# A change to a kernel

A Trainium2 kernel in raw Bass. Each change is traced through the code before it is run; then its result is given, and at the end why.

## The inputs

From the reference program:

~~~python
D_MODEL = 1024
BATCH = 1
SEQ = 512
DEPTH = 1
CHUNK = 64
HEAD_DIM = 64
SWA_Q_HEADS = 8
SWA_KV_HEADS = 2
SWA_WINDOW = 128
SWA_WIN_CHUNKS = SWA_WINDOW // CHUNK
FOX_HEADS = 8
FOX_BLOCK = 128
MEM_LEN = 256
MEM_HEADS = 4
MEM_HEAD_DIM = D_MODEL // MEM_HEADS
D_FF = 2816
N_BRANCH = 2
ROPE_THETA = 10000.0
LN_EPS = 1e-5
NEG_INF = -1e30
ALPHA = (2.0 * DEPTH) ** 0.25
BETA = (8.0 * DEPTH) ** -0.25
SWA_Q = SWA_Q_HEADS * HEAD_DIM
SWA_KV = SWA_KV_HEADS * HEAD_DIM
FOX_W = FOX_HEADS * HEAD_DIM
IN_SIZES = (SWA_Q, SWA_KV, SWA_KV, FOX_W, FOX_W, FOX_W, FOX_HEADS, N_BRANCH * D_MODEL)
kernel_name = "hybrid_swa_sink_fox_macaron_deepnorm_layer"
~~~

The reference program's inputs, by name, type and shape:

~~~text
x: float32 [1, 512, 1024]
mem: float32 [1, 256, 1024]
ffn1_w_gate: float32 [1, 1024, 2816]
ffn1_w_up: float32 [1, 1024, 2816]
ffn1_w_down: float32 [1, 2816, 1024]
ln1_g: float32 [1, 1024]
ln1_b: float32 [1, 1024]
mix_w_in: float32 [1, 1024, 4360]
mix_b_gate: float32 [1, 2, 1024]
mix_b_forget: float32 [1, 8]
swa_sinks: float32 [1, 8]
mix_w_branch_swa: float32 [1, 512, 1024]
mix_w_branch_fox: float32 [1, 512, 1024]
mix_w_out: float32 [1, 1024, 1024]
ln2_g: float32 [1, 1024]
ln2_b: float32 [1, 1024]
mem_w_q: float32 [1, 1024, 1024]
mem_w_k: float32 [1, 1024, 1024]
mem_w_v: float32 [1, 1024, 1024]
mem_w_o: float32 [1, 1024, 1024]
ln3_g: float32 [1, 1024]
ln3_b: float32 [1, 1024]
ffn2_w_gate: float32 [1, 1024, 2816]
ffn2_w_up: float32 [1, 1024, 2816]
ffn2_w_down: float32 [1, 2816, 1024]
ln4_g: float32 [1, 1024]
ln4_b: float32 [1, 1024]
~~~

## The kernel

This version passes the check below. Parts that the changes do not touch are left out, as marked.

~~~python
from contextlib import ExitStack
import concourse.bass as bass
from concourse import mybir
F32 = mybir.dt.float32
F32R = mybir.dt.float32r
BF16 = mybir.dt.bfloat16
ACT = mybir.ActivationFunctionType
ALU = mybir.AluOpType
AX = mybir.AxisListType
P = 128
D = 1024
SEQ = 512
TB = SEQ // P
KC = D // P
HALF = 512
HD = 64
SWA_HEADS, SWA_KV, FOX_HEADS = 8, 2, 8
WINDOW = 256
CHUNK = 64
MEM = 256
# ... lines 21 to 39 left out
U_MK = U_FFN1 + 6 * FF_PAIRS
U_F = U_MK + KC
# ... lines 42 to 49 left out
U_OUT = U_G1 + 12
U_MV = U_OUT + KC
# ... lines 52 to 58 left out
T_X3 = T_X2 + 2 * TB
FOX_COPIES = P // FOX_HEADS
POOL_BLOCKS = (TB - 1, TB - 1, TB - 1, 2)
# ... lines 62 to 67 stand in the diff
O_VS = O_KS + 1
O_QS = O_VS + 1
O_QF = O_QS + 4
# ... lines 71 to 76 left out
HEADS = SWA_HEADS + FOX_HEADS
T_F, T_C, T_VS = 0, 1, 2
def fill(slot):
    first = 3 * (slot // 2) + (slot % 2)
    return range(first, first + 1 + slot % 2)
def t_uses():
    n, heads, values = T_VS + 1, [], {}
    for slot in range(HEADS + 1):
# ... lines 85 to 93 left out
T_HEAD, T_VF, T_END = t_uses()
FOX_AT = {3: (0, 512), 2: (512, 384), 0: (896, 128), 1: (1024, 256)}
FOX_T = {0: 0, 1: 512, 2: 1024, 3: 896}
SWA_T = {0: 0, 1: 256, 2: 512, 3: 768}
def fox_transposes():
    every = [(q, k, FOX_T[k] + P * (q - k)) for k in range(TB) for q in range(k, TB)]
    return [[x for x in every if x[2] // HALF == b] for b in range(3)]
def swa_transposes():
    every = [(q, k, SWA_T[k] + P * (q - k)) for k in range(TB) for q in (k, k + 1) if q < TB]
    return [[x for x in every if x[2] // HALF == b] for b in range(2)]
def program(nc, t, out, x_spill):
    ctx = ExitStack()
    with ctx:
        base = [(nc.sbuf_base + 63) // 64 * 64]
        def place(name, shape, dt, at=None):
            size = 2 if dt == BF16 else 4
            for n in shape[1:]:
                size *= n
            where = base[0] if at is None else at
            if at is None:
                base[0] += (size + 31) // 32 * 32
            return nc.alloc_sbuf_tensor_at(name, shape, dt, offset=where)
        def zone(kib):
            where = base[0]
            base[0] += kib * 1024
# ... lines 119 to 126 stand in the diff
        h_hi = place("h_hi", [P, 2, SEQ], F32R, z_r)
        h_lo = place("h_lo", [P, 2, SEQ], F32R, z_r + 4096)
        os_hi = place("os_hi", [P, 4, SEQ], F32R, z_r)
# ... lines 130 to 135 stand in the diff
        m0_lo = place("m0_lo", [P, 4, SEQ], F32R, z_r + 8192)
        m1_hi = place("m1_hi", [P, 4, SEQ], F32R, z_xh)
        m1_lo = place("m1_lo", [P, 4, SEQ], F32R, z_xl)
        om_hi = place("om_hi", [P, KC, SEQ], F32R, z_r)
        om_lo = place("om_lo", [P, KC, SEQ], F32R, z_r + 16384)
        raw = place("raw", [P, RAW, D], F32)
        z_a, z_b, z_q, z_v = zone(16), zone(16), zone(8), zone(8)
        z_p = zone(10)
        xa = place("xa", [P, TB, D], F32, z_a)
        xb = place("xb", [P, TB, D], F32, z_b)
# ... lines 146 to 149 left out
        ks_hh = place("ks_hh", [P, SWA_KV, SEQ], F32R, z_a + 8192)
        ks_ll = place("ks_ll", [P, SWA_KV, SEQ], F32R, z_a + 12288)
        kf = place("kf", [P, 4, SEQ], F32, z_b)
        q_st = place("q_st", [P, 2, SEQ], F32R, z_b + 8192)
        k_hh = place("k_hh", [P, 2, SEQ], F32R, z_b + 12288)
        z_k = zone(4)
        pm_hi = place("pm_hi", [P, 2 * HALF], F32R, z_p + 5120)
# ... lines 157 to 163 stand in the diff
        sig = place("sig", [P, 2, SEQ], F32, z_q)
        hf = place("hf", [P, 2, SEQ], F32, z_q + 4096)
        fz = place("fz", [P, SEQ], F32, z_v)
        fe = place("fe", [P, SEQ], F32, z_v + 2048)
# ... lines 168 to 174 stand in the diff
        tri_f = place("tri_f", [P, SEQ], F32, z_p + 5120)
        rot = [place(f"rot{i}", [P, SEQ], F32, at) for i, at in enumerate((z_p + 2048, z_q + 2048))]
        kraw = place("kraw", [P, SEQ], F32, z_p + 7168)
        cos_t = place("cos_t", [P, SEQ], F32, z_q + 4096)
        sin_t = place("sin_t", [P, SEQ], F32, z_q + 6144)
        z_km = zone(8)
# ... lines 181 to 187 stand in the diff
        c_lo = place("c_lo", [P, SEQ], BF16, z_p + 1024)
        c_q = place("c_q", [P, SEQ], BF16)
        c_k = place("c_k", [P, SEQ], BF16)
# ... lines 191 to 196 left out
        pick = place("pick", [P, 6, FOX_HEADS], F32)
        pick_part = place("pick_part", [P, 8], F32)
        pick_head = place("pick_head", [P, FOX_HEADS], F32)
# ... lines 200 to 215 left out
        ps = [ctx.enter_context(nc.psum_tensor(f"bank{i}", [P, HALF], F32)) for i in range(2)]
        sc = ctx.enter_context(nc.psum_tensor("banks_scores", [P, 3 * HALF], F32))
        ps += [sc[:, HALF * i:HALF * (i + 1)] for i in range(3)]
        ps += [ctx.enter_context(nc.psum_tensor(f"bank{i}", [P, HALF], F32)) for i in range(5, 8)]
        landed = [sem(f"unit_landed{i}") for i in range(RAW)]
        unit_hi = sem("unit_hi")
        unit_lo = sem("unit_lo")
        unit_used = sem("unit_used")
# ... lines 224 to 245 left out
        f_act, f_dve = sem("f_act"), sem("f_dve")
        t_full = sem("t_full")
        t_free = [sem(f"t_free{i}") for i in range(2)]
# ... lines 249 to 254 stand in the diff
        rope_sin = sem("rope_sin")
        angles_in, rope_cos, rope_done, ks_made = sem("angles_in"), sem("rope_cos"), sem("rope_done"), sem("ks_made")
        merged, merged_hi, merged_lo = sem("merged"), sem("merged_hi"), sem("merged_lo")
# ... lines 258 to 266 left out
        def rows_of(H):
            own, other = slice(HD * (H % 2), HD * (H % 2 + 1)), slice(HD * (1 - H % 2), HD * (2 - H % 2))
            return own, other
        def query_key(H):
            if H < SWA_HEADS:
                return qs[:, H // 2, :], None
            m = (H - SWA_HEADS) // 2
# ... lines 274 to 276 left out
        def t_is_out(eng, n):
            eng.wait_ge(t_free[n % 2], n // 2 + 1)
# ... lines 279 to 284 stand in the diff
            return ps[i][:, :]
        def tile_sums(f, pair, j):
# ... lines 287 to 299 left out
        def halves(n, b):
            if n == 3 and b == TB - 1:
                return slice(0, HALF), slice(HALF, D)
            return (slice(0, D),)
        def turned(i):
# ... lines 305 to 311 stand in the diff
            def load(n, src, form=None, off=None):
                dst = raw[:, n % RAW, :]
                if form == "columns":
                    dst = dst.rearrange("p (k c) -> p k c", k=KC)
                elif form == "branch":
                    dst = dst.rearrange("p (k c) -> p k c", k=4)
                elif form == "forget":
                    dst = raw[:, n % RAW, 0:KC * FOX_HEADS].rearrange("p (k c) -> p k c", k=KC)
                if off is not None:
                    sp.wait_ge(unit_lo, off + (n - RAW + 1))
                elif n >= RAW:
                    sp.wait_ge(unit_lo, n - RAW + 1)
                sp.dma_start(dst, src).then_inc(landed[n % RAW], 16)
# ... lines 325 to 387 left out
        def _(pool):
# ... lines 389 to 435 left out
            for e in range(2):
                _, other = rows_of(e)
                step(nc.gpsimd.memset(k_low[other, e, :].bitcast(F32), 0.0))
            step(nc.gpsimd.memset(pick[:, :, :], 0.0))
            nc.gpsimd.affine_select(out=pick[:, :, :], in_=pick[:, :, :], compare_op=ALU.not_equal, fill=1.0, base=0,
                                    pattern=[[-FOX_HEADS, 6], [-1, FOX_HEADS]], channel_multiplier=1).then_inc(consts, 1)
# ... lines 442 to 444 left out
            pool.wait_ge(unit_used, 1)
# ... lines 446 to 458 left out
            for h in range(FOX_HEADS):
                if h >= 2:
                    pool.wait_ge(s_full, SWA_HEADS + h - 1)
                nc.gpsimd.tensor_scalar(c_qh[:, h % 2, :], c_q[:, :], pick_head[:, h:h + 1], None, ALU.mult).then_inc(cq_made, 1)
                pool.wait_ge(cq_made, h + 1)
            pool.wait_ge(s_full, HEADS)
            for b in range(TB):
                pool.dma_start(xb[:, b, :], x_spill[b * P:(b + 1) * P, :]).then_inc(back, 16)
            pool.wait_ge(o_full, HEADS)
# ... lines 468 to 475 left out
            load_gains(4)
            layer_norm(3, xb, 1)
# ... lines 478 to 484 stand in the diff
                return pe.matmul(dst, lo, mhi, start=False, stop=stop)
            def ready(n, off=None):
                pe.wait_ge(unit_lo, n + 1 if off is None else off + (n + 1))
            def project(n, dst, acts=(xT_hi, xT_lo), width=SEQ):
                hi, lo = (r.rearrange("p (k c) -> p k c", k=KC) for r in parts(n))
                for k in range(KC):
                    mm = split_product(dst, hi[:, k, :], lo[:, k, :], acts[0][:, k, 0:width], acts[1][:, k, 0:width],
                                       k == 0, k == KC - 1)
                mm.then_inc(unit_used, 1)
            def turn(src, dst, c0):
                for c in range(4):
                    mm = pe.transpose(dst[:, c * P:(c + 1) * P], src[:, (c0 + c) * P:(c0 + c + 1) * P], ident[:, :])
                return mm
            def turn_rows(n, src):
                for e in range(2):
# ... lines 500 to 503 left out
                    turn(src, bank(xt_bank(n + e)), 4 * e).then_inc(xt_full, 1)
            def ffn(f, n0):
# ... lines 506 to 513 left out
                def half_units(n, side, part, units=range(2)):
                    toks = slice(SEQ // 2 * part, SEQ // 2 * (part + 1))
                    for m in units:
                        ready(n + m)
                        hi, lo = (r.rearrange("p (k c) -> p k c", k=KC) for r in parts(n + m))
                        for k in range(KC):
                            mm = split_product(bank(2 * side + m)[:, toks], hi[:, k, :], lo[:, k, :], xT_hi[:, k, toks],
                                               xT_lo[:, k, toks], k == 0, k == KC - 1)
                        if part == 1:
                            mm.then_inc(unit_used, 1)
# ... lines 524 to 652 left out
            def branch(n, o, b_hi, b_lo):
                ready(n)
                hi, lo = (r.rearrange("p (k c) -> p k c", k=4) for r in parts(n))
                for e in range(2):
                    proj_is_out(pe, o + e - 2)
                    cols = slice(e * P, (e + 1) * P)
                    for k in range(4):
                        mm = split_product(bank((o + e) % 2), hi[:, k, cols], lo[:, k, cols], b_hi[:, k, :], b_lo[:, k, :],
                                           k == 0, k == 3)
                    mm.then_inc(*((branch_full, 1) if e == 0 else (unit_used, 1)))
# ... lines 663 to 666 left out
            def scores(H):
# ... lines 668 to 673 left out
                if H < SWA_HEADS:
                    if H == 0:
                        pe.wait_ge(ks_split, 1)
                    for q in range(TB):
                        at = sc[:, WINDOW * q:WINDOW * (q + 1)]
                        pe.matmul(at, ident_b[:, :], (mask_s if q else mask_0)[:, :], start=True, stop=False)
                        k0 = P * max(q - 1, 0)
                        mm = logits(at[:, WINDOW - (P * (q + 1) - k0):], slice(q * P, (q + 1) * P), slice(k0, P * (q + 1)),
                                    ks_hh[:, H // 4, :], ks_ll[:, H // 4, :], True)
                else:
                    h = H - SWA_HEADS
                    pe.wait_ge(cq_made, h + 1)
                    for q in (3, 2, 0, 1):
# ... lines 687 to 689 left out
                        logits(sc[:, c0:c0 + w], tok, slice(0, w), k_hh[:, h % 2, :], k_low[:, h % 2, :], False)
                        mm = pe.matmul(sc[:, c0 + w - P:c0 + w], ident_b[:, :], mask_c[:, :], start=False, stop=True)
                mm.then_inc(s_full, 1)
            def transposed_probs(H, banks=range(2)):
                pe.wait_ge(p_done, H + 1)
                for b in banks:
                    n, blocks = head_uses(H)[b], (swa_transposes() if H < SWA_HEADS else fox_transposes())[b]
                    dst = t_bank(n)
                    for q, k, col in blocks:
                        src = p_at(H, q, k)
                        mm = pe.transpose(dst[:, col - HALF * b:col - HALF * b + P], prob[:, src:src + P], ident[:, :])
                    mm.then_inc(t_full, 1)
# ... lines 702 to 719 stand in the diff
            project_out(U_KS, O_KS)
            pe.wait_ge(f_dve, 2)
            turn(fe, t_bank(T_F), 0).then_inc(t_full, 1)
# ... lines 723 to 725 left out
            dst = t_bank(T_C)
            for k in range(TB):
                mm = pe.matmul(dst[:, k * P:], lsn[:, k, :], tri_f[:, 0:SEQ - k * P], start=k == 0, stop=k == TB - 1)
            mm.then_inc(t_full, 1)
            project_out(U_QS, O_QS)
            proj_is_out(pe, O_VS)
            turn(gate[:, 0, :], t_bank(T_VS), 0).then_inc(t_full, 1)
# ... lines 733 to 735 left out
            for H in range(HEADS):
                if H == SWA_HEADS + 1:
                    values(H - 2)
                for i, u in enumerate(fill(H % 8)):
# ... lines 740 to 743 left out
                    else:
                        pe.wait_ge(o_lo, SWA_HEADS // 2)
# ... lines 746 to 757 left out
                elif H < SWA_HEADS:
                    for u in fill(H):
                        if u >= 8:
                            proj_is_out(pe, O_VF + u - 8)
                            turn(gate[:, (u - 7) % 2, :], t_bank(T_VF[u - 8]), 0).then_inc(t_full, 1)
# ... lines 763 to 834 left out
            def mem_values(h):
                for m in range(MB):
                    pe.wait_ge(mt_free[m], h + 1)
                for e in range(2):
                    if h >= 1:
                        pe.wait_ge(om_lo_done, 2 * h + e - 1)
                    for m in range(MB):
                        c0 = 2 * P * h + P * e
                        keys = slice(HALF * m, HALF * (m + 1))
                        mm = split_product(bank(6 + e), vm_hi[:, m, c0:c0 + P], vm_lo[:, m, c0:c0 + P], pm_hi[:, keys],
                                           pm_lo[:, keys], m == 0, m == MB - 1)
                    mm.then_inc(om_full, 1)
# ... lines 847 to 873 left out
            def memory_touched(j):
                if 2 <= j < 4:
                    pe.wait_ge(exp_done, HEADS + MEM_HEADS)
# ... lines 877 to 884 left out
        def _(act):
            copy = ACT.Copy
# ... lines 887 to 898 stand in the diff
            def high(dst, src, done):
                nc.scalar.activation(dst, src, copy).then_inc(done, 1)
            def turned_high(n, dst, b):
                act.wait_ge(xt_full, n + 1)
                e = n % 2
                high(dst[:, 4 * e:4 * e + 4, b * P:(b + 1) * P], turned(xt_bank(n)), xt_hi)
# ... lines 905 to 922 left out
            def ffn(f, n0):
                chunk0 = 2 * FF_PAIRS * f
                def sigmoid(side, n, chunk, i=None):
                    if i is None:
                        act.wait_ge(unit_used, n + 1)
                        if chunk >= 2:
                            act.wait_ge(gated, chunk - 1)
                    else:
                        act.wait_ge(unit_used, i * 6 + (n + 1))
                        act.wait_ge(gated, i * 2 + (chunk - 1))
                    nc.scalar.activation(sig[:, side, :], bank(2 * side), ACT.Sigmoid).then_inc(sig_done, 1)
                def hidden_high(side, chunk, used, i=None):
                    act.wait_ge(h_full, chunk + 1 if i is None else i * 2 + (chunk + 1))
                    act.wait_ge(unit_used, used if i is None else i * 6 + used)
# ... lines 937 to 976 left out
            for m in range(KC):
                act.wait_ge(unit_used, U_MK + m + 1)
                nc.scalar.activation(km[:, m, :], bank((O_MK + m) % 2)[:, 0:MEM], copy).then_inc(proj_free[(O_MK + m) % 2], 1)
# ... lines 980 to 988 left out
            def output(n, o):
                act.wait_ge(unit_used, n + 1)
                return bank(o % 2)
            def rotary_parts(x, n, o, turn, scale):
                src, half = output(n, o), HD // 2
# ... lines 994 to 996 left out
                for first in range(0, P, HD):
                    low_half, high_half = slice(first, first + half), slice(first + half, first + HD)
                    nc.scalar.activation(rot[turn % 2][low_half, :], src[high_half, :], copy, scale=-scale)
                    ins = nc.scalar.activation(rot[turn % 2][high_half, :], src[low_half, :], copy, scale=scale)
                ins.then_inc(proj_free[o % 2], 1)
            prep(U_F + 4)
            act.wait_ge(bias_made, 2)
            nc.scalar.activation(fz[:, :], output(U_F, O_F), ACT.Identity, bias=b_f[:, 0:1]).then_inc(proj_free[O_F % 2], 1)
# ... lines 1005 to 1011 left out
            nc.scalar.activation(gate[:, 0, :], output(U_VS, O_VS), copy).then_inc(proj_free[O_VS % 2], 1)
            act.wait_ge(spilled, 16 * TB)
            act.wait_ge(rope_done, 1)
            for kv in range(SWA_KV):
# ... lines 1016 to 1031 stand in the diff
                    nc.scalar.activation(esink[:, :], ntop[:, :], ACT.Exp, bias=sinks[:, sink:sink + 1])
                for q, (c0, w) in sorted(at.items()):
# ... lines 1034 to 1043 stand in the diff
            def stack_high(H):
                own, other = rows_of(H)
                q, k = query_key(H)
                if H < SWA_HEADS:
                    act.wait_ge(rope_done, H // 2 + 2)
                elif H == SWA_HEADS:
# ... lines 1050 to 1053 left out
                ins = nc.scalar.activation(q_st[own, H % 2, :], q[own, :], copy)
                if k is not None:
                    nc.scalar.activation(k_hh[own, H % 2, :], k[own, :], copy)
                    ins = nc.scalar.activation(k_hh[other, H % 2, :], k[own, :], copy)
                ins.then_inc(stack_hi, 1)
            stack_high(0)
            at_swa = {q: (WINDOW * q, WINDOW) for q in range(TB)}
# ... lines 1061 to 1068 stand in the diff
                        if u in (1, 2):
                            act.wait_ge(rope_done, 5)
                        if u < 4:
                            nc.scalar.activation(qf[:, u, :], output(n, o), copy, scale=QK_SCALE).then_inc(proj_free[o % 2], 1)
                        elif u >= 8:
                            v = u - 8
                            act.wait_ge(t_full, (T_VF[v - 2] if v >= 2 else T_VS) + 1)
                            nc.scalar.activation(gate[:, (v + 1) % 2, :], output(n, o), copy).then_inc(proj_free[o % 2], 1)
                    else:
                        n = U_G0 + u
                        prep(n + 4)
                        if u % 3 < 2:
                            o, m = O_G0 + 4 * (u // 3) + u % 3, 2 * (u // 3) + u % 3
                            if m >= 2:
                                proj_is_out(act, o - 2)
# ... lines 1084 to 1096 stand in the diff
                    act.wait_ge(unit_used, U_G1 + 11)
                hi = (m0_hi if m < 4 else m1_hi)[:, m % 4, :]
                nc.scalar.activation(hi, part[:, m, :], copy, scale=0.5).then_inc(merged_hi, 1)
            for u in range(12):
                n = U_G1 + u
                prep(n + 4)
                if u % 3 < 2:
                    o, m = O_G1 + 4 * (u // 3) + u % 3, 2 * (u // 3) + u % 3
                    if m >= 2:
                        act.wait_ge(merged, m - 1)
                    else:
# ... lines 1108 to 1115 stand in the diff
            prep(U_OUT + 4)
            act.wait_ge(unit_used, U_G1 + 12)
            for n in range(T_MEM2, T_X2):
# ... lines 1119 to 1121 left out
            for m in range(5, KC):
                prep(U_OUT + m)
# ... lines 1124 to 1133 left out
            act.wait_ge(unit_used, U_MV + KC)
# ... lines 1135 to 1137 left out
            def query_high(c):
                h, m, o = c // 2, c % 2, O_MQ + c
                if h >= 2:
                    act.wait_ge(s_full, HEADS + h - 1)
                nc.scalar.activation(qm_hi[:, h % 2, m, :], output(U_MQ + c, o), copy, scale=MEM_SCALE).then_inc(qm_hi_done, 1)
# ... lines 1143 to 1149 left out
            for h in range(MEM_HEADS + 1):
# ... lines 1151 to 1160 left out
                if h < MEM_HEADS:
                    exponentials(HEADS + h, at_swa)
# ... lines 1163 to 1170 left out
        @block.vector
        def _(dve):
            def low(dst, src, hi, done):
# ... lines 1174 to 1180 stand in the diff
                low(dst, src, hi, unit_lo)
            def turned_low(n, hi, lo, b):
                dve.wait_ge(xt_hi, n + 1)
                e = n % 2
                at = (slice(None), slice(4 * e, 4 * e + 4), slice(b * P, (b + 1) * P))
                low(lo[at], turned(xt_bank(n)), hi[at], xt_lo)
            def scale_residual(x, blocks, turned_uses=None, done=(scaled, 1)):
                for b in blocks:
                    if turned_uses is not None:
                        dve.wait_ge(xt_full, turned_uses + 2 * b + 2)
                    nc.vector.tensor_scalar(x[:, b, :], x[:, b, :], ALPHA, None, ALU.mult).then_inc(*done)
            def add_tile(x, j, src, done):
                at = (slice(None), j // 2, slice(HALF * (j % 2), HALF * (j % 2 + 1)))
                nc.vector.tensor_tensor(x[at], x[at], src, ALU.add).then_inc(done, 1)
            def block_stats(n, x, b, done, count):
                dve.wait_ge(done, count)
                for e in range(2):
                    nc.vector.bn_stats(stats[:, b, e, :], x[:, b, HALF * e:HALF * (e + 1)]).then_inc(stats_done, 1)
# ... lines 1199 to 1214 left out
            def last_blocks(x):
# ... lines 1216 to 1222 left out
                for cols in halves(3, b):
                    nc.vector.scalar_tensor_tensor(out=x[:, b, cols], in0=x[:, b, cols], scalar=rstd[:, b:b + 1],
                                                   in1=ln_b[:, cols], op0=ALU.mult, op1=ALU.add).then_inc(last_done, 1)
# ... lines 1226 to 1318 left out
            def rotate(x, o):
# ... lines 1320 to 1326 left out
                nc.vector.tensor_tensor(x, x, buf[:, :], ALU.add).then_inc(rope_done, 1)
# ... lines 1328 to 1335 left out
            dve.wait_ge(t_full, T_F + 1)
            nc.vector.tensor_copy(lsn[:, :, :].rearrange("p k c -> p (k c)"), bank(5 + T_F % 2)).then_inc(t_free[T_F % 2], 1)
# ... lines 1338 to 1340 left out
            dve.wait_ge(t_full, T_C + 1)
# ... lines 1342 to 1344 left out
            nc.vector.tensor_tensor(fz[:, :], c, c_hi[:, :], ALU.subtract).then_inc(t_free[T_C % 2], 1)
# ... lines 1346 to 1353 left out
            for side, (first, acc, dst) in enumerate(((3, fa, c_q), (0, fb, c_k))):
                nc.vector.tensor_scalar(acc[:, :], c_hi[:, :], pick_part[:, first:first + 1], pick_part[:, 6 + side:7 + side],
                                        ALU.mult, ALU.add).then_inc(f_dve, 1)
                dve.wait_ge(f_dve, 7 + side)
                nc.vector.scalar_tensor_tensor(out=acc[:, :], in0=c_mid[:, :], scalar=pick_part[:, first + 1:first + 2],
                                               in1=acc[:, :], op0=ALU.mult, op1=ALU.add).then_inc(c_made, 1)
# ... lines 1360 to 1376 stand in the diff
                dve.wait_ge(s_full, H + 1)
                if len({w for _, w in at.values()}) == 1:
                    nc.vector.tensor_reduce(top[:, :], sc[:, 0:TB * WINDOW].rearrange("p (q k) -> p q k", q=TB), AX.X, ALU.max)\
                        .then_inc(top_done, 1)
                else:
                    for q, (c0, w) in at.items():
                        ins = nc.vector.tensor_reduce(top[:, q:q + 1], sc[:, c0:c0 + w], AX.X, ALU.max)
                    ins.then_inc(top_done, 1)
                dve.wait_ge(top_done, H + 1)
                if sink is None:
# ... lines 1387 to 1390 left out
            def normalize_probs(H, at, sink=None):
                dve.wait_ge(exp_done, H + 1)
                if sink is not None:
                    nc.vector.tensor_tensor(rsum[:, :], rsum[:, :], esink[:, :], ALU.add).then_inc(sink_added, 1)
                    dve.wait_ge(sink_added, sink + 1)
                nc.vector.reciprocal(rinv[:, :], rsum[:, :]).then_inc(inverse_done, 1)
                dve.wait_ge(inverse_done, H + 1)
# ... lines 1398 to 1408 stand in the diff
                    branches[0] += 1
                else:
                    dve.wait_ge(unit_used, n + 1)
                return bank((o + e) % 2)
            def stack_low(H):
                own, other = rows_of(H)
                q, k = query_key(H)
                dve.wait_ge(stack_hi, H + 1)
                ins = nc.vector.tensor_tensor(q_st[other, H % 2, :], q[own, :], q_st[own, H % 2, :].bitcast(F32), ALU.subtract)
                if k is not None:
                    ins = nc.vector.tensor_tensor(k_low[own, H % 2, :], k[own, :], k_hh[own, H % 2, :].bitcast(F32), ALU.subtract)
                ins.then_inc(stack_lo, 1)
            dve.wait_ge(ks_made, 1)
            for kv in range(SWA_KV):
                src = slice(HD * kv, HD * (kv + 1))
                for e in range(2):
                    ins = nc.vector.tensor_tensor(ks_ll[HD * e:HD * (e + 1), kv, :], kraw[src, :], ks_hh[src, kv, :].bitcast(F32),
                                                  ALU.subtract)
            ins.then_inc(ks_split, 1)
            stack_low(0)
            branches = [0]
# ... lines 1430 to 1437 stand in the diff
                        m, o = u - 4, O_QF + u
                        dve.wait_ge(unit_used, n + 1)
                        nc.vector.tensor_copy(kf[:, m, :], bank(o % 2)).then_inc(proj_free[o % 2], 1)
                    elif H >= SWA_HEADS and u % 3 == 2:
                        o = O_G0 + 4 * (u // 3) + 2
                        for e in range(2):
                            m = 2 * (u // 3) + e
                            proj_is_out(dve, o + e - 2)
                            nc.vector.scalar_tensor_tensor(out=part[:, m, :], in0=gate[:, e, :], scalar=1.0,
                                                           in1=branch_output(n, o, e), op0=ALU.add, op1=ALU.mult)\
# ... lines 1448 to 1468 stand in the diff
                nc.vector.scalar_tensor_tensor(out=lo[:, m % 4, :], in0=part[:, m, :], scalar=0.5,
                                               in1=hi[:, m % 4, :].bitcast(F32), op0=ALU.mult, op1=ALU.subtract)\
                    .then_inc(merged_lo, 1)
            for u in range(12):
# ... lines 1473 to 1480 stand in the diff
                        m = 2 * (u // 3) + e
                        proj_is_out(dve, o + e - 2)
                        nc.vector.scalar_tensor_tensor(out=gate[:, e, :], in0=gate[:, e, :], scalar=1.0,
                                                       in1=branch_output(n, o, e), op0=ALU.add, op1=ALU.mult)\
                            .then_inc(proj_free[(o + e) % 2], 1)
                        proj_is_out(dve, o + e)
                        nc.vector.tensor_tensor(part[:, m, :], part[:, m, :], gate[:, e, :], ALU.add).then_inc(merged, 1)
# ... lines 1488 to 1490 left out
            split(U_OUT + 4)
# ... lines 1492 to 1497 left out
            def project_tiles(s, ln, n0, t0, splits, last_splits):
                dve.wait_ge(scaled, TB * (s + 1))
                for b in range(TB):
                    for e in range(2):
# ... lines 1502 to 1504 left out
                        else:
                            dve.wait_ge(unit_used, n0 + KC)
# ... lines 1507 to 1528 left out
            for b in range(MB):
                for half in range(2):
                    cols = slice(half * HALF, (half + 1) * HALF)
# ... lines 1532 to 1598 left out
~~~

## The check

Each version is built for the chip and then run in the instruction-level simulator with its race detector on. The run must end, and the outputs must be finite and agree with the reference within bounds. A version can fail by a data race, a semaphore race, a deadlock, NaN or inf, wrong values, a read of memory that it has not written, or a refusal by the build. The simulator fills memory that was never written with NaN and refuses most reads of bytes that still belong to an earlier tile.

## Change 1, to the kernel above

~~~diff
--- before.py
+++ after.py
@@ -62,6 +62,14 @@
 AFTER_MK = (1, 3, 4, 5)
 RAW = 3
 RING = 6
+MIX_RING = 4
+def slot(n):
+    return (n - U_F) % MIX_RING if U_F <= n < U_OUT else n % RING
+def slot_user(n):
+    for m in range(n - 1, -1, -1):
+        if slot(m) == slot(n):
+            return m
+    return None
 O_MK = 0
 O_F = O_MK + KC
 O_KS = O_F + 1
@@ -119,8 +127,10 @@
             return where
         def sem(name):
             return ctx.enter_context(nc.semaphore(name))
-        ring_hi = place("ring_hi", [P, RING, D], F32R)
-        ring_lo = place("ring_lo", [P, RING, D], F32R)
+        z_hi, z_lo = zone(4 * RING), zone(4 * RING)
+        ring_hi = place("ring_hi", [P, RING, D], F32R, z_hi)
+        ring_lo = place("ring_lo", [P, RING, D], F32R, z_lo)
+        z_hi_end, z_lo_end = z_hi + 4096 * MIX_RING, z_lo + 4096 * MIX_RING
         z_xh, z_xl, z_r = zone(16), zone(16), zone(32)
         xT_hi = place("xT_hi", [P, KC, SEQ], F32R, z_xh)
         xT_lo = place("xT_lo", [P, KC, SEQ], F32R, z_xl)
@@ -130,6 +140,9 @@
         os_lo = place("os_lo", [P, 4, SEQ], F32R, z_r + 8192)
         of_hi = place("of_hi", [P, 4, SEQ], F32R, z_r + 16384)
         of_lo = place("of_lo", [P, 4, SEQ], F32R, z_r + 24576)
+        os_sum = place("os_sum", [P, 4, SEQ], F32, z_r + 8192)
+        of_sum = place("of_sum", [P, 4, SEQ], F32, z_r + 24576)
+        vs_parts = place("vs_parts", [P, TB, SWA_KV, 3, HD], F32R, z_r + 16384)
         memT_hi = place("memT_hi", [P, KC, MEM], F32R, z_r + 16384)
         memT_lo = place("memT_lo", [P, KC, MEM], F32R, z_r + 24576)
         m0_hi = place("m0_hi", [P, 4, SEQ], F32R, z_r)
@@ -157,7 +170,7 @@
         pm_lo = place("pm_lo", [P, 2 * HALF], F32R, z_k)
         k_low = place("k_low", [P, 2, SEQ], F32R, z_k)
         qf = place("qf", [P, 4, SEQ], F32, z_q)
-        vf = place("vf", [P, TB, FOX_HEADS * HD], F32, z_v)
+        vf_parts = [place(f"vf_parts{i}", [P, TB, 2, 4, HD], F32R, at) for i, at in enumerate((z_v, z_hi_end))]
         vm_hi = place("vm_hi", [P, MB, D], F32R, z_v)
         vm_lo = place("vm_lo", [P, MB, D], F32R, z_q)
         mem_in = place("mem_in", [P, MB, D], F32, z_v)
@@ -168,7 +181,8 @@
         fa = place("fa", [P, SEQ], F32, z_v + 4096)
         fb = place("fb", [P, SEQ], F32, z_v + 6144)
         prob = place("prob", [P, 1280], F32, z_p)
-        probT = place("probT", [P, 1280], F32, z_p + 5120)
+        probT_hi = place("probT_hi", [P, 1280], F32R, z_p + 5120)
+        probT_lo = place("probT_lo", [P, 1280], F32R, z_lo_end)
         ln_g = place("ln_g", [P, D], F32, z_p)
         ln_b = place("ln_b", [P, D], F32, z_p + 4096)
         lsn = place("lsn", [P, TB, P], F32, z_p)
@@ -181,7 +195,7 @@
         km = place("km", [P, KC, MEM], F32, z_km)
         km_lo = place("km_lo", [P, KC, MEM], F32R, z_km)
         km_hi = place("km_hi", [P, KC, MEM], F32R, base[0])
-        vs = place("vs", [P, TB, P], F32)
+        o_other = place("o_other", [P, SEQ], F32)
         gate = place("gate", [P, 2, SEQ], F32)
         c_hi = place("c_hi", [P, SEQ], BF16, z_p + 4096)
         c_mid = place("c_mid", [P, SEQ], BF16, z_p)
@@ -249,6 +263,8 @@
         s_full, top_done, ntop_done, exp_done = sem("s_full"), sem("top_done"), sem("ntop_done"), sem("exp_done")
         sink_added, inverse_done, p_done = sem("sink_added"), sem("inverse_done"), sem("p_done")
         o_full, o_hi, o_lo = sem("o_full"), sem("o_hi"), sem("o_lo")
+        o_moved, o_added = sem("o_moved"), sem("o_added")
+        v_hi, probs_hi = sem("v_hi"), sem("probs_hi")
         ks_split = sem("ks_split")
         stack_hi, stack_lo = sem("stack_hi"), sem("stack_lo")
         c_made, cq_made = sem("c_made"), sem("cq_made")
@@ -279,6 +295,8 @@
         def head_uses(H):
             n = T_HEAD[H]
             return range(n, n + (2 if H < SWA_HEADS else 3))
+        def probs_width(H, e):
+            return ((HALF, 3 * P) if H < SWA_HEADS else (HALF, HALF, 2 * P))[e]
         def p_at(H, q, k):
             return WINDOW * q + P * (k - q + 1) if H < SWA_HEADS else FOX_AT[q][0] + P * k
         def bank(i):
@@ -305,7 +323,7 @@
             return ps[i][:, :].rearrange("p (c n) -> p c n", n=P)
         def forget_views(n, ring):
             src = raw[:, n % RAW, 0:KC * FOX_HEADS].rearrange("p (k h) -> p k h", k=KC).unsqueeze(2)
-            dst = ring[:, n % RING, :].rearrange("p (k r h) -> p k r h", k=KC, h=FOX_HEADS)
+            dst = ring[:, slot(n), :].rearrange("p (k r h) -> p k r h", k=KC, h=FOX_HEADS)
             return src.to_broadcast([P, KC, FOX_COPIES, FOX_HEADS]), dst
         @block.sync
         def _(sp):
@@ -478,7 +496,7 @@
         @block.tensor
         def _(pe):
             def parts(n):
-                return ring_hi[:, n % RING, :], ring_lo[:, n % RING, :]
+                return ring_hi[:, slot(n), :], ring_lo[:, slot(n), :]
             def split_product(dst, hi, lo, mhi, mlo, start, stop):
                 pe.matmul(dst, hi, mhi, start=start, stop=False)
                 pe.matmul(dst, hi, mlo, start=False, stop=False)
@@ -702,18 +720,20 @@
             def values(H):
                 for n in head_uses(H):
                     t_is_out(pe, n)
-                if H % 2 == 0 and H >= 2:
-                    pe.wait_ge(o_lo, H // 2)
-                dst = ps[7][HD * (H % 2):HD * (H % 2 + 1), :]
+                if H >= 1:
+                    pe.wait_ge(o_added, H)
                 for k in range(TB):
                     if H < SWA_HEADS:
-                        v = vs[:, k, HD * (H // 4):HD * (H // 4 + 1)]
+                        v = vs_parts[:, k, H // 4, H % 2:H % 2 + 2, :]
                         end, src = min(SEQ, P * k + WINDOW), SWA_T[k]
                     else:
                         h = H - SWA_HEADS
-                        v = vf[:, k, HD * h:HD * (h + 1)]
+                        v = vf_parts[h // 4][:, k, h // 2 % 2, 2 * (h % 2):2 * (h % 2) + 2, :]
                         end, src = SEQ, FOX_T[k]
-                    mm = pe.matmul(dst[:, P * k:end], v, probT[:, src:src + end - P * k], start=k == 0, stop=k == TB - 1,
+                    v = v.rearrange("p a d -> p (a d)")
+                    cols = slice(src, src + end - P * k)
+                    pe.matmul(bank(7)[:, P * k:end], v, probT_hi[:, cols], start=k == 0, stop=False, skip_group_check=True)
+                    mm = pe.matmul(bank(7)[:, P * k:end], v, probT_lo[:, cols], start=False, stop=k == TB - 1,
                                    skip_group_check=True)
                 mm.then_inc(o_full, 1)
             project_out(U_F, O_F)
@@ -887,12 +907,12 @@
             def prep(n, i=None):
                 if i is None:
                     act.wait_ge(landed[n % RAW], 16 * (n // RAW + 1))
-                    if n >= RING:
-                        act.wait_ge(unit_used, n - RING + 1)
+                    if slot_user(n) is not None:
+                        act.wait_ge(unit_used, slot_user(n) + 1)
                 else:
                     act.wait_ge(landed[n % RAW], i * 32 + 16 * (n // RAW + 1))
                     act.wait_ge(unit_used, i * 6 + max(n - RING + 1, 0))
-                src, dst = raw[:, n % RAW, :], ring_hi[:, n % RING, :]
+                src, dst = raw[:, n % RAW, :], ring_hi[:, slot(n), :]
                 if n == U_F:
                     src, dst = forget_views(n, ring_hi)
                 nc.scalar.activation(dst, src, copy).then_inc(unit_hi, 1)
@@ -1016,16 +1036,29 @@
                 for e in range(2):
                     ins = nc.scalar.activation(ks_hh[HD * e:HD * (e + 1), kv, :], kraw[HD * kv:HD * (kv + 1), :], copy)
             ins.then_inc(ks_made, 1)
+            def value_parts_high(dst, use, pairs):
+                act.wait_ge(t_full, use + 1)
+                src = turned(5 + use % 2).rearrange("p c (v d) -> p c v d", v=2)
+                for at in pairs:
+                    ins = nc.scalar.activation(dst[at], src, copy)
+                ins.then_inc(v_hi, 1)
+            every = slice(None)
             for m in range(4):
+                if m == 1:
+                    value_parts_high(vs_parts, T_VS, ((every, every, every, 0), (every, every, every, 2)))
                 prep(U_QS + m + 4)
                 rotary_parts(qs[:, m, :], U_QS + m, O_QS + m, 1 + m, QK_SCALE)
             def copied_probs(H):
                 for e, n in enumerate(head_uses(H)):
-                    if e != 1:
-                        act.wait_ge(t_full, n + 1)
-                        w = HALF if e == 0 else 2 * P
-                        nc.scalar.activation(probT[:, HALF * e:HALF * e + w], bank(5 + n % 2)[:, 0:w], copy)\
-                            .then_inc(t_free[n % 2], 1)
+                    act.wait_ge(t_full, n + 1)
+                    w = probs_width(H, e)
+                    high(probT_hi[:, HALF * e:HALF * e + w], bank(5 + n % 2)[:, 0:w], probs_hi)
+            def output_other(H):
+                act.wait_ge(o_full, H + 1)
+                if H >= 1:
+                    act.wait_ge(o_added, H)
+                own, other = rows_of(H)
+                nc.scalar.activation(o_other[own, :], ps[7][other, :], copy).then_inc(o_moved, 1)
             def exponentials(H, at, sink=None):
                 act.wait_ge(ntop_done, H + 1)
                 if sink is not None:
@@ -1034,10 +1067,9 @@
                     ins = nc.scalar.activation(prob[:, c0:c0 + w], sc[:, c0:c0 + w], ACT.Exp, bias=ntop[:, q:q + 1],
                                                accum_out=rsum[:, q:q + 1])
                 ins.then_inc(exp_done, 1)
-            def pair_high(H):
-                act.wait_ge(o_full, H + 1)
-                m = H // 2
-                high((os_hi if m < 4 else of_hi)[:, m % 4, :], bank(7), o_hi)
+            def pair_high(m):
+                act.wait_ge(o_added, 2 * m + 2)
+                high((os_hi if m < 4 else of_hi)[:, m % 4, :], (os_sum if m < 4 else of_sum)[:, m % 4, :], o_hi)
             def gate_tanh(n, o, g, m):
                 nc.scalar.activation(gate[:, m % 2, :], output(n, o), ACT.Tanh, bias=b_gate[:, g, m:m + 1], scale=0.5)\
                     .then_inc(proj_free[o % 2], 1)
@@ -1061,8 +1093,6 @@
             act.wait_ge(small_in, 48)
             for H in range(HEADS):
                 for i, u in enumerate(fill(H % 8)):
-                    if i == 1 and 3 <= H != SWA_HEADS + 1:
-                        pair_high(H - 2)
                     if H < SWA_HEADS:
                         n, o = U_QF + u, O_QF + u
                         prep(n + 4)
@@ -1084,13 +1114,19 @@
                             else:
                                 act.wait_ge(t_full, T_VF[3] + 1)
                             gate_tanh(n, o, 0, m)
+                if H >= 2:
+                    output_other(H - 2)
                 if H >= 1:
                     copied_probs(H - 1)
-                if H == SWA_HEADS:
-                    pair_high(H - 1)
+                if H < SWA_HEADS:
+                    for u in fill(H):
+                        if u >= 8:
+                            value_parts_high(vf_parts[(u - 8) // 2][:, :, (u - 8) % 2], T_VF[u - 8], ((every, every, slice(0, 4, 3)),))
                 exponentials(H, at_swa if H < SWA_HEADS else FOX_AT, H if H < SWA_HEADS else None)
                 if H + 1 < HEADS:
                     stack_high(H + 1)
+                if H >= 3 and H % 2:
+                    pair_high((H - 3) // 2)
             def merged_high(m):
                 act.wait_ge(merged, m + 1)
                 if m >= 4:
@@ -1108,8 +1144,10 @@
                         proj_is_out(act, O_G1 - 2 + m)
                     gate_tanh(n, o, 1, m)
                 if u == 0:
+                    output_other(HEADS - 2)
                     copied_probs(HEADS - 1)
-                    pair_high(HEADS - 1)
+                    output_other(HEADS - 1)
+                    pair_high(HEADS // 2 - 1)
                 if u in (3, 6):
                     for m in (0, 1) if u == 3 else (2, 3):
                         merged_high(m)
@@ -1174,7 +1212,7 @@
                 nc.vector.tensor_tensor(dst, src, hi.bitcast(F32), ALU.subtract).then_inc(done, 1)
             def split(n, i=None):
                 dve.wait_ge(unit_hi, n + 1 if i is None else i * 6 + (n + 1))
-                src, dst, hi = raw[:, n % RAW, :], ring_lo[:, n % RING, :], ring_hi[:, n % RING, :]
+                src, dst, hi = raw[:, n % RAW, :], ring_lo[:, slot(n), :], ring_hi[:, slot(n), :]
                 if n == U_F:
                     src, dst = forget_views(n, ring_lo)
                     hi = forget_views(n, ring_hi)[1]
@@ -1360,17 +1398,30 @@
                 dve.wait_ge(c_made, 1 + 2 * side)
                 nc.vector.scalar_tensor_tensor(out=dst[:, :], in0=c_lo[:, :], scalar=pick_part[:, first + 2:first + 3],
                                                in1=acc[:, :], op0=ALU.mult, op1=ALU.add).then_inc(c_made, 1)
+            heads_hi = [0]
+            def value_parts_low(lo, hi, use):
+                heads_hi[0] += 1
+                dve.wait_ge(v_hi, heads_hi[0])
+                low(lo, turned(5 + use % 2).rearrange("p c (v d) -> p c v d", v=2), hi, t_free[use % 2])
             split(U_QS + 4)
-            dve.wait_ge(t_full, T_VS + 1)
-            nc.vector.tensor_copy(vs[:, :, :].rearrange("p k c -> p (k c)"), bank(5 + T_VS % 2)).then_inc(t_free[T_VS % 2], 1)
+            value_parts_low(vs_parts[:, :, :, 1, :], vs_parts[:, :, :, 0, :], T_VS)
             for m in range(1, 4):
                 split(U_QS + m + 4)
                 rotate(qs[:, m - 1, :], O_QS + m - 1)
-            def copied_probs(H):
-                n = head_uses(H)[1]
-                dve.wait_ge(t_full, n + 1)
-                w = 3 * P if H < SWA_HEADS else HALF
-                nc.vector.tensor_copy(probT[:, HALF:HALF + w], bank(5 + n % 2)[:, 0:w]).then_inc(t_free[n % 2], 1)
+            copied = [0]
+            def copied_probs(H, banks=range(2)):
+                for e in banks:
+                    n, w = head_uses(H)[e], probs_width(H, e)
+                    cols = slice(HALF * e, HALF * e + w)
+                    copied[0] += 1
+                    dve.wait_ge(probs_hi, copied[0])
+                    low(probT_lo[:, cols], bank(5 + n % 2)[:, 0:w], probT_hi[:, cols], t_free[n % 2])
+            def output_sum(H):
+                own, _ = rows_of(H)
+                m = H // 2
+                dve.wait_ge(o_moved, H + 1)
+                nc.vector.tensor_tensor((os_sum if m < 4 else of_sum)[own, m % 4, :], ps[7][own, :], o_other[own, :], ALU.add)\
+                    .then_inc(o_added, 1)
             def maxima(H, at, sink=None):
                 if H == 0:
                     dve.wait_ge(small_in, 48)
@@ -1398,11 +1449,10 @@
                 for q, (c0, w) in sorted(at.items()):
                     ins = nc.vector.tensor_scalar(prob[:, c0:c0 + w], prob[:, c0:c0 + w], rinv[:, q:q + 1], None, ALU.mult)
                 ins.then_inc(p_done, 1)
-            def pair_low(H):
-                m = H // 2
+            def pair_low(m):
                 dve.wait_ge(o_hi, m + 1)
-                hi, lo = (os_hi, os_lo) if m < 4 else (of_hi, of_lo)
-                low(lo[:, m % 4, :], bank(7), hi[:, m % 4, :], o_lo)
+                hi, lo, both = (os_hi, os_lo, os_sum) if m < 4 else (of_hi, of_lo, of_sum)
+                low(lo[:, m % 4, :], both[:, m % 4, :], hi[:, m % 4, :], o_lo)
             def branch_output(n, o, e):
                 if e == 0:
                     dve.wait_ge(branch_full, branches[0] + 1)
@@ -1430,8 +1480,6 @@
             at_swa = {q: (WINDOW * q, WINDOW) for q in range(TB)}
             for H in range(HEADS):
                 for i, u in enumerate(fill(H % 8)):
-                    if i == 1 and 3 <= H != SWA_HEADS + 1:
-                        pair_low(H - 2)
                     n = (U_QF if H < SWA_HEADS else U_G0) + u
                     split(n + 4)
                     if H < SWA_HEADS and 4 <= u < 8:
@@ -1448,21 +1496,24 @@
                                 .then_inc(proj_free[(o + e) % 2], 1)
                 if H == 0:
                     rotate(qs[:, 3, :], O_QS + 3)
+                if H >= 2:
+                    output_sum(H - 2)
                 if H >= 1:
                     copied_probs(H - 1)
                 if H < SWA_HEADS:
                     for u in fill(H):
                         if u >= 8:
-                            v, use = u - 8, T_VF[u - 8]
-                            dve.wait_ge(t_full, use + 1)
-                            nc.vector.tensor_copy(vf[:, :, v * P:(v + 1) * P], turned(5 + use % 2)).then_inc(t_free[use % 2], 1)
+                            parts_f = vf_parts[(u - 8) // 2][:, :, (u - 8) % 2]
+                            value_parts_low(parts_f[:, :, 1:3], parts_f[:, :, 0:4:3], T_VF[u - 8])
                 at, sink = (at_swa, H) if H < SWA_HEADS else (FOX_AT, None)
                 maxima(H, at, sink)
-                if H == SWA_HEADS:
-                    pair_low(H - 1)
+                if H > SWA_HEADS:
+                    copied_probs(H - 1, (2,))
                 normalize_probs(H, at, sink)
                 if H + 1 < HEADS:
                     stack_low(H + 1)
+                if H >= 3 and H % 2:
+                    pair_low((H - 3) // 2)
             def merged_low_part(m):
                 dve.wait_ge(merged_hi, m + 1)
                 hi, lo = (m0_hi, m0_lo) if m < 4 else (m1_hi, m1_lo)
@@ -1473,8 +1524,10 @@
                 n = U_G1 + u
                 split(n + 4)
                 if u == 0:
-                    copied_probs(HEADS - 1)
-                    pair_low(HEADS - 1)
+                    output_sum(HEADS - 2)
+                    copied_probs(HEADS - 1, range(3))
+                    output_sum(HEADS - 1)
+                    pair_low(HEADS // 2 - 1)
                 if u % 3 == 2:
                     o = O_G1 + 4 * (u // 3) + 2
                     for e in range(2):
~~~

### Trace

**Step 1. The hunks in order.**
- Constants: `MIX_RING = 4`, `slot(n)`, `slot_user(n)`. Units from `U_F` up to `U_OUT` use ring slots 0..3.
- Placement: `z_hi_end` and `z_lo_end` name ring slots 4 and 5. New `os_sum` (over `os_lo`), `of_sum` (over `of_lo`), `vs_parts` (over `of_hi`), `vf_parts` (in `z_v` and `z_hi_end`), `probT_hi`, `probT_lo`. `o_other` replaces `vs`.
- Semaphores: `o_moved`, `o_added`, `v_hi`, `probs_hi`. Helper `probs_width`.
- `forget_views`, `parts`, `prep` and `split` index with `slot(n)`; `prep` waits on `slot_user(n)`.
- PE `values`: two 128-row matmuls per k into bank 7; waits `o_added >= H`.
- ACT: `value_parts_high`, a new `copied_probs`, `output_other`, and `pair_high(m)` reading the summed buffer. The calls of `pair_high` move.
- DVE: `value_parts_low`, `copied_probs`, `output_sum`, `pair_low(m)`. The calls of `pair_low` move.
- The G1 tail at `u == 0` gains the last two heads' moves and sums.

**Step 2. Space and sizes.** The two zones are 4*6 = 24 KiB, equal to a ring of 6*1024*4 bytes. One `vf_parts` takes 4*2*4*64*4 = 8192 bytes, equal to `z_v` and to two ring slots. `probT_lo` takes 5120 of 8192. `vs_parts` takes 4*2*3*64*4 = 6144 of the 8192 of `of_hi`. `o_other` and the removed `vs` are both 2048 bytes. The total does not grow.

**Step 3. Value layout.** For `vs_parts` the third axis is hi, lo, hi. H even takes 0:2 (hi, lo) and H odd takes 1:3 (lo, hi), so the own rows hold the hi product and the other rows the lo product. For `vf_parts` the axis is hi, lo, lo, hi. ACT writes `slice(0, 4, 3)` = 0 and 3, and DVE writes 1:3 from the same source halves. An even h reads 0:2 and an odd h reads 2:4. All parts are written, and the sum of the two row halves is the full product.

**Step 4. Bank 7.** `output_other(H)` waits `o_full >= H+1`, then copies the other rows to `o_other[own]`. `output_sum(H)` waits `o_moved >= H+1`, reads `ps[7][own, :]`, and increments `o_added`. `values(H+1)` waits `o_added >= H+1`. ACT reads, then DVE reads, then PE writes: each pair is ordered by a completion increment, as the Trainium skill's PSUM page requires per bank and quadrant. Its first matmul has `start=k == 0` and covers the whole 512 columns, because both `min(SEQ, P * k + WINDOW)` and the written region need attention for SWA: at k=0 the end is 256, not 512.

**Step 5. Correction to the last sentence.** At k=0 an SWA head writes columns 0..255 only. The start flag clears the bits of the whole 2 KiB bank by the same page, so columns 256..383 at k=1 and 384..511 at k=2 are overwritten first and added afterwards. The lo matmul of each k follows its hi matmul over the same columns and adds. The values are right.

**Step 6. Do `vf_parts[1]` and `probT_lo` meet later units in slots 4 and 5?** Mixing units never take them. After `U_OUT` they return with `n % RING`, and `slot_user` does not know of the borrowed data. Those preps come no earlier than `prep(n + 4)` with u = 8 in the G1 loop. ACT has already passed `output_other(HEADS - 1)` at u == 0, whose wait is `o_full >= 16`, so the last reader is finished. DVE passed `output_sum(HEADS - 1)` at the same point.

**Step 7. Probability counts.** ACT increments `probs_hi` twice per SWA head and three times per FoX head. DVE consumes heads 0..7 with `range(2)`, heads 8..14 with `range(2)` then `(2,)`, and head 15 with `range(3)`. `H > SWA_HEADS` starts the third piece at H=9 for head 8. The counts match.

**Step 8. When is each pair ready?** The new call in both loops is `if H >= 3 and H % 2`, with m = (H-3)//2, at the end of the body. H=3 gives m=0, H=5 gives 1, H=7 gives 2, H=9 gives 3. The removed lines are the calls before the second filling unit and `if H == SWA_HEADS: pair_low(H - 1)`, which finished pair 3 (heads 6 and 7) inside H=8. Who needs pair 3 early?

**Step 9. PE at H=9.** `fill(9 % 8)` = `fill(1)`: first = 3*0+1 = 1, so the range is 1, 2. PE first runs `values(7)`, which needs `o_added >= 7`; `output_sum(6)` at H=8 supplies it. Unit u=1 is a gate. Unit u=2 has u % 3 == 2 and is the first branch product. The printed `else` arm has `pe.wait_ge(o_lo, SWA_HEADS // 2)`, that is `o_lo >= 4`. The arm's condition is in left-out lines, but ACT takes `u % 3 < 2` for gates and DVE takes `u % 3 == 2` for branches in the same enumeration, and the branch reads all four SWA pairs.

**Step 10. DVE at H=9.** By then `pair_low` has run for m = 0, 1, 2, so `o_lo` is 3. In the fill loop, u=2 goes to `elif H >= SWA_HEADS and u % 3 == 2`, and `branch_output(n, o, 0)` does `dve.wait_ge(branch_full, branches[0] + 1)` = 1. `branch_full` is incremented by PE's `branch`, after `o_lo >= 4`. The fourth `o_lo` is `pair_low(3)`, at the end of this same DVE iteration. The queue is in order, so DVE cannot reach it. PE waits for DVE and DVE waits for PE.

**Step 11. ACT at H=9.** For u=2, `prep(U_G0 + 6)` has `slot_user` = `U_G0 + 2`, so ACT waits `unit_used >= U_G0 + 3`, the end of that same branch unit. `output_other(7)` and `pair_high(3)` stand after it. That is a second cycle through ACT, caused by the four-slot ring. Either cycle alone stops the kernel.

**Step 12. Could anything stop it earlier?** Entering the four-slot ring, `prep(U_F)` may wait for a late MK unit. The surrounding preps are in left-out lines, so nothing is concluded. `prep(U_F + 4)` waits for unit `U_F`, whose inputs are already prepared. For the QF units, `prep(n + 4)` waits for unit n, which needs the projection freed two uses before. These close. `vs_parts` over `memT_hi` is written after that wait for `U_F`, which follows the MK units on PE.

**Step 13. Weighing.** The layout, the bank 7 handoff and the borrowed slots hold. The moved pair calls leave `o_lo` at 3 while the first branch needs 4, and both ACT and DVE sit ahead of the call that would supply it. This does not depend on timing. The forecast is a deadlock at H=9.

Verdict before the run: it deadlocks (chance of passing: 4 in 100).

### Result

The version deadlocked.

~~~text
DeadlockException: Deadlock detected!
simulate(): machine quiescent with 8 timeline(s) still parked — deadlock:
  Core 0: ACT waits for PE, PE waits for DVE, DVE waits for ACT.
  The program has branches, so an instruction said to be still to come may never run.
  Core 0: ACT is stuck at I-5295 (Activation, kernel.py:918): unit_used (Sem105) is 95 and must be >= 96. PE I-2353 (Matmult, kernel.py:503) would add 1, but comes 24 instructions after I-2328, where PE is stuck; 63 more instructions would add to it.
  Core 0: PE is stuck at I-2328 (EventSemaphore, just before kernel.py:501): o_lo (Sem157) is 3 and must be >= 4. DVE I-6524 (TensorTensor, kernel.py:1212) would add 1, but comes 21 instructions after I-6491, where DVE is stuck; 4 more instructions would add to it.
  Core 0: DVE is stuck at I-6491 (TensorTensor, kernel.py:1212): unit_hi (Sem103) is 99 and must be >= 100. ACT I-5295 (Activation, kernel.py:918) would add 1, but ACT is stuck at it; 61 more instructions would add to it.
  Core 0: PL is stuck at I-571 (TensorScalarPtr, kernel.py:480): s_full (Sem148) is 9 and must be >= 10. PE I-2383 (Matmult, kernel.py:709) would add 1, but comes 50 instructions after I-2328, where PE is stuck; 10 more instructions would add to it.
  Core 0: SP is stuck at I-290 (DMACopy, kernel.py:342): unit_lo (Sem104) is 99 and must be >= 100. DVE I-6491 (TensorTensor, kernel.py:1212) would add 1, but DVE is stuck at it; 61 more instructions would add to it.
~~~

## Trying a fix

Steps 9 and 11 found it: `o_lo` 3 against 4 is PE's, `unit_used` 95 against 96 ACT's. DVE stops before step 10's place, in `split` on `unit_hi` 99 against 100. Head 7's sum and pair 3 must precede the H=9 units in both loops, as `values(7)` does.

~~~diff
--- before.py
+++ after.py
@@ -1115,5 +1115,5 @@
                                 act.wait_ge(t_full, T_VF[3] + 1)
                             gate_tanh(n, o, 0, m)
-                if H >= 2:
+                if H >= 2 and H != SWA_HEADS + 1:
                     output_other(H - 2)
                 if H >= 1:
@@ -1126,5 +1126,8 @@
                 if H + 1 < HEADS:
                     stack_high(H + 1)
-                if H >= 3 and H % 2:
+                if H == SWA_HEADS:
+                    output_other(H - 1)
+                    pair_high(H // 2 - 1)
+                elif H >= 3 and H % 2 and H != SWA_HEADS + 1:
                     pair_high((H - 3) // 2)
             def merged_high(m):
@@ -1497,5 +1500,5 @@
                 if H == 0:
                     rotate(qs[:, 3, :], O_QS + 3)
-                if H >= 2:
+                if H >= 2 and H != SWA_HEADS + 1:
                     output_sum(H - 2)
                 if H >= 1:
@@ -1513,5 +1516,8 @@
                 if H + 1 < HEADS:
                     stack_low(H + 1)
-                if H >= 3 and H % 2:
+                if H == SWA_HEADS:
+                    output_sum(H - 1)
+                    pair_low(H // 2 - 1)
+                elif H >= 3 and H % 2 and H != SWA_HEADS + 1:
                     pair_low((H - 3) // 2)
             def merged_low_part(m):
~~~

At the end of H=8, `values(7)` needs only `o_added >= 7` and head 7's copies, both supplied earlier in that iteration. `o_moved`, `o_added`, `o_hi` and `o_lo` then advance before the first branch, each still once per head or pair because H=9 skips them. The later FoX heads, the G1 tail and the return to six slots have not been run, and their PE order is partly left out. A hidden second fault is the main risk. Chance of passing: 80 in 100.

The patched version passed the check.

The run confirms that the pair order closes the cycle and that the forecast's feared second fault does not appear; the patched version was not run on a chip. The patch cures the fault: heads and pairs are handled once each, and the four-slot ring, split values and summed buffers all stay. It gives up only the later place of head 7's sum and pair 3. The top of iteration 9, before the filling loop, is the same place in each queue. The words "must precede the H=9 units" above are stricter than the code asks: the calls need to stand only before the `prep` and `split` of the u = 2 unit, since the u = 1 unit does not wait for `o_lo`. No run tested the ACT and DVE hunks apart.

## Why change 1 failed

In in-order queues, a call that supplies a wait must stand ahead of everything in its own queue that depends on that wait. Change 1 broke it: in iteration 9, `pair_high(3)` and `pair_low(3)` stand behind the `prep` and `split` of `U_G0 + 6`, which depend on the branch unit that waits for `o_lo >= 4`. The passing kernel kept it by `if H == SWA_HEADS:` with `pair_high(H - 1)` and `pair_low(H - 1)`, which came before iteration 9's units. A chip would hang too: the Trainium skill's page on debugging hangs names an unsatisfiable set of semaphore waits as a cause.

The trace in hindsight. The forecast was right, and steps 8, 9 and 11 decided it.

Step 10 is false in "PE waits for DVE and DVE waits for PE". `split(n + 4)` stands before `branch_output`, so DVE waits for ACT there and never reaches the `branch_full` wait. The cycle that step 11 calls second is the reported one; that the other alone would also hang follows from the code, not from a run. The patched version removes both.

Step 4's "covers the whole 512 columns" is false for SWA heads: k = 0 writes 256. Step 5 corrected it.

Step 9 inferred a left-out condition for the `o_lo` arm, and the message confirms that PE waits there. The run got past step 12's doubt about `prep(U_F)`.

To carry over. When a change moves a producing call to a later point of a loop body, or shortens a ring, list for every engine the waits that now stand ahead of that call, starting with the prefetch at the top of the body, and check whether any depends on the consumer of the moved result.
